# A change to a kernel

A Trainium2 kernel in Tile. Each change is traced through the code before it is run; then its result is given, and at the end why.

## The inputs

From the reference program:

~~~python
D_MODEL = 1024
BATCH = 1
SEQ = 512
DEPTH = 2
DEC_BATCH = 1
DEC_SEQ = 256
PAST_LEN = 128
HEAD_DIM = 64
N_ATT_HEADS = 8
D_ATT = N_ATT_HEADS * HEAD_DIM
D_CONV = D_MODEL - D_ATT
D_IN = 3 * D_ATT + 2 * D_CONV
CONV_KERNEL = 31
FFN_CONV_KERNEL = 3
D_FF = 2816
DILATED_PATTERNS = ((128, 1), (512, 4), (2048, 16))
N_BUCKETS = 32
REL_MAX_DIST = 1024
EPS = 1e-6
NEG = -1e30
ATT_SCALE = 1.0 / math.sqrt(HEAD_DIM)
kernel_name = "hybrid_dilated_conformer_encoder"
_drawn_inputs = setup_inputs
def setup_inputs(seed: int = 0) -> dict:
    key = jax.random.key(seed)
    ks = jax.random.split(key, 20)
    f32 = jnp.float32
    nrm = lambda k, shape, s: jax.random.normal(k, shape, f32) * s
    return {
        "x_prompt": nrm(ks[0], (BATCH, SEQ, D_MODEL), 1.0),
        "x_sample": nrm(ks[1], (DEC_BATCH, DEC_SEQ, D_MODEL), 1.0),
        "c_prompt": nrm(ks[2], (BATCH, D_MODEL), 1.0),
        "c_sample": nrm(ks[3], (DEC_BATCH, D_MODEL), 1.0),
        "rel_bias": nrm(ks[4], (N_BUCKETS, N_ATT_HEADS), 0.5),
        "norm1_g": 1.0 + nrm(ks[5], (DEPTH, D_MODEL), 0.05),
        "norm2_g": 1.0 + nrm(ks[6], (DEPTH, D_MODEL), 0.05),
        "w_ada": nrm(ks[7], (DEPTH, D_MODEL, 6 * D_MODEL), 0.5 * D_MODEL ** -0.5),
        "b_ada": nrm(ks[8], (DEPTH, 6 * D_MODEL), 0.02),
        "w_in": nrm(ks[9], (DEPTH, D_MODEL, D_IN), D_MODEL ** -0.5),
        "q_norm_g": 1.0 + nrm(ks[10], (DEPTH, HEAD_DIM), 0.05),
        "k_norm_g": 1.0 + nrm(ks[11], (DEPTH, HEAD_DIM), 0.05),
        "conv_dw_w": nrm(ks[12], (DEPTH, CONV_KERNEL, D_CONV), CONV_KERNEL ** -0.5),
        "conv_dw_b": nrm(ks[13], (DEPTH, D_CONV), 0.02),
        "conv_ln_g": 1.0 + nrm(ks[14], (DEPTH, D_CONV), 0.05),
        "conv_ln_b": nrm(ks[15], (DEPTH, D_CONV), 0.02),
        "w_out": nrm(ks[16], (DEPTH, D_MODEL, D_MODEL), D_MODEL ** -0.5),
        "w_up": nrm(ks[17], (DEPTH, D_MODEL, 2 * D_FF), D_MODEL ** -0.5),
        "ffn_dw_w": nrm(ks[18], (DEPTH, FFN_CONV_KERNEL, D_FF), FFN_CONV_KERNEL ** -0.5),
        "w_down": nrm(ks[19], (DEPTH, D_FF, D_MODEL), D_FF ** -0.5),
    }
def setup_inputs(seed=0):
    import zlib
    import numpy as np
    out = dict(_drawn_inputs(seed))
    spreads = {}
    factors = {'rel_bias': 3.025,
     'norm1_g': 4.844,
     'q_norm_g': 8.0,
     'k_norm_g': 8.0,
     'conv_dw_b': 8.0,
     'conv_ln_g': 4.951,
     'conv_ln_b': 8.0}
    for name, (base, spread) in spreads.items():
        noise = np.random.default_rng([zlib.crc32(name.encode()), seed]).standard_normal(out[name].shape)
        drawn = base * np.exp(spread * noise) if base else spread * noise
        out[name] = __import__('jax').numpy.asarray(drawn.astype(out[name].dtype))
    for name, factor in factors.items():
        out[name] = (out[name] * factor).astype(out[name].dtype)
    return out
~~~

## The kernel

This version passes the check below. Parts that the changes do not touch are left out, as marked.

~~~python
import heapq
import math
from contextlib import ExitStack
import numpy as np
import concourse.bass as bass
import concourse.tile as tile
from concourse import mybir
from concourse._compat import with_exitstack
from concourse.masks import make_identity
F32 = mybir.dt.float32
F32R = mybir.dt.float32r
AF = mybir.ActivationFunctionType
ALU = mybir.AluOpType
PSUM = bass.MemoryType.PSUM
P = 128
D = 1024
NT = 768
S0, S1 = 512, 256
GROUPS = ((0, S0), (S0, S1))
L = 2
KD = D // P
HD = 64
NH = 8
DFF = 2816
NF = DFF // P
TAPS = 31
PAD = TAPS // 2
OFF1 = S0 + PAD
UPW = NT + 3 * PAD
ACW = NT + PAD
EPS = 1e-6
BIG = 1e30
CHUNKS = (4, 4, 4, 4, 2, 4)
RAW = 5
ACT = 28
EARLY = 3.0
NEAR = 0.8
HALF = NT // 2
SEVEN = (NF + 1, 6)
SUMS_FROM = (NF, 1)
SUMS_RATE = (0.6, 0.75)
AR = 2
PAIRS = 4
ADA_MIX = (2, 20)
ADA_FFN = (4, 56)
RATES = (0.7, 0.7, 0.5, 0.8)
GAPS = (0.9, 0.9, 0.6)
AT_DELAY = (0.5, 2.5, 2.2, 2.0)
LN_DELAY = (1.6, 2.0, 1.6, 1.0)
QK_DELAY = (3.0, 2.5)
TILE_GAP = (0.8, 0.5)
SUM_DELAY = (1.0, 8.0)
SQ_DELAY = (0.0, 1.0)
LIVE = 5
NORM_ACT = True
class Times:
    def __init__(self):
        self.free = {}
        self.ready = {}
    def of(self, *aps):
        return max([self.ready.get(a.tensor.name, 0.0) for a in aps] or [0.0])
def _width(a):
    return math.prod(list(a.shape)[1:])
class Engine:
    def __init__(self, times, engine, name):
        self.t, self.e, self.name = times, engine, name
        times.free[name] = 0.0
    def cost(self, op, out, ins, kw):
        n = max(_width(out), max([_width(a) for a in ins] or [0]) if op == "tensor_reduce" else 0)
        space = any(a.space == PSUM for a in ins)
        if self.name == "DVE":
            pointer = sum(_width(a) == 1 for a in ins) > 0 and op in ("scalar_tensor_tensor",)
            rate = 0.55 if op in ("tensor_scalar", "tensor_copy", "tensor_scalar_mul") and not space and n >= 64 else 1.042
            return (n * rate + 150 + 65 * pointer + 85 * ("accum_out" in kw)) / 1e3
        if self.name == "ACT":
            fixed = 160 if space else 200
            return (n * 0.833 + fixed + 80 * (not isinstance(kw.get("scale", 1.0), float)) + 190 * ("accum_out" in kw)) / 1e3
        if self.name == "POOL":
            return 2.4 if kw.get("op") == ALU.pow else (n * 2.15 + 200) / 1e3
        return 0.0
    def __getattr__(self, op):
        f = getattr(self.e, op)
        def call(*args, par=1, **kw):
            named = [kw[k] for k in ("out", "accum_out") if isinstance(kw.get(k), bass.AP)]
            ins = [a for k, a in kw.items() if isinstance(a, bass.AP) and k not in ("out", "accum_out")]
            plain = [a for a in args if isinstance(a, bass.AP)]
            outs = named if "out" in kw else plain[:1] + named
            ins += plain if "out" in kw else plain[1:]
            r = f(*args, **kw)
            t = self.t
            start = max(t.free[self.name], t.free["PE"] + (0.2 if any(a.space == PSUM and a.tensor.name not in t.ready for a in ins) else -EARLY), t.of(*ins))
            if self.name == "PE":
                if op == "transpose":
                    d, late = 0.109, 0.2
                else:
                    m = args[2] if len(args) > 2 else kw["rhs"]
                    n = _width(m)
                    d = (n * 0.4336 + 7 if m.dtype == F32R else max(n * 1.7, 200)) / 1e3 / par
# ... lines 99 to 104 left out
            for o in outs:
                t.ready[o.tensor.name] = end
            return r
        return call
@with_exitstack
def encoder(ctx: ExitStack, tc: tile.TileContext, xT, cT, rel_bias, onehot, nlog, wada, wadaT, wada_g2, bada,
# ... lines 111 to 114 left out
    V, S, G = (Engine(times, e, n) for e, n in ((nc.vector, "DVE"), (nc.scalar, "ACT"), (nc.gpsimd, "POOL")))
    pool = lambda name, bufs, **k: ctx.enter_context(tc.tile_pool(name=name, bufs=bufs, **k))
# ... lines 117 to 119 left out
    whl = pool("whl", PAIRS)
    att = pool("att", 4)
    small = pool("small", 6)
    psum = pool("psum", 8, space=PSUM)
    dram = pool("dram", 1, space=bass.MemoryType.DRAM)
    def at(name):
        return act.tile([P, NT], F32R, tag="act", name=name)
    def af(name):
        return act.tile([P, NT], F32, tag="act", name=name)
    def wide(name, w, kind=F32):
        return act.tile([P, w], kind, tag="wide", name=name, bufs=5)
    def bank(name):
        return psum.tile([P, 512], F32, tag="ps", name=name)
    busy = [0]
    def tmp(name, held=True):
        busy[0] += held
        return att.tile([P, 512], F32, tag="sp", name=name, bufs=6)
    def st(name, n):
        return small.tile([P, n], F32, tag=f"s{n}", name=name)
# ... lines 139 to 143 left out
    done = set()
    demand = {}
    side = {"gen": None, "gap": 1.0, "acc": 0.0}
    conv_bg = {"gen": None, "rate": 0.0, "acc": 0.0}
    def after(dt, fn):
        seq[0] += 1
        heapq.heappush(due, (clock[0] + dt, seq[0], fn))
    def task(fn, *aps):
        state = []
        def run():
            if not state:
                state.append(1)
                fn()
        after(max(times.of(*aps) - clock[0], 0.0), run)
        return run
    def run_due():
        while due and due[0][0] <= clock[0] + near[0]:
            heapq.heappop(due)[2]()
    def conv_step(force=False):
        if conv_bg["gen"] is not None and (force or conv_bg["acc"] >= 0.86):
            conv_bg["acc"] -= 0.86
            if next(conv_bg["gen"], 0) == 0:
                conv_bg["gen"] = None
    def side_step():
        if side["gen"] is not None and next(side["gen"], 0) == 0:
            side["gen"] = None
    def tick(dt, main=True):
        clock[0] += dt
        times.free["PE"] = clock[0]
        run_due()
        if main:
            feed()
        if conv_bg["gen"] is not None:
            conv_bg["acc"] = min(conv_bg["acc"] + dt * conv_bg["rate"], 2.0)
            conv_step()
        if main and side["gen"] is not None:
            side["acc"] = min(side["acc"] + dt, 1.5 * side["gap"])
            if side["acc"] >= side["gap"]:
                side["acc"] -= side["gap"]
                side_step()
# ... lines 184 to 198 left out
    ident = const.tile([P, P], F32, name="ident")
    make_identity(nc, ident)
    ones = const.tile([P, 1], F32, name="ones")
    V.memset(ones, 1.0)
    mhalf = const.tile([P, 16], F32, name="mhalf")
    V.memset(mhalf, -0.5)
    sel = const.tile([P, 2], F32, name="sel")
# ... lines 206 to 209 left out
    def load_const(name, src):
        t = const.tile(list(src.shape), F32, name=name)
        nc.sync.dma_start(t, src)
        return t
    c_sb = load_const("c_sb", cT)
    sc = const.tile([P, KD, 32], F32, name="sc")
# ... lines 216 to 220 left out
    x = [const.tile([P, NT], F32, name=f"x{j}") for j in range(KD)]
# ... lines 222 to 224 left out
    def ada_items(l, kind, js):
        return [("a", l, kind, j, q) for j in js for q in range(2)]
    FIRST = [[], []]
    def layer_items(l):
# ... lines 229 to 234 left out
        for n, nk in enumerate(CHUNKS):
# ... lines 236 to 254 left out
        return [("w", a) for a in mix], ff
    def spread(items, extra, first, last):
        out, n = [], 0
        for i, it in enumerate(items):
            out.append(it)
            while n < len(extra) and i >= first + n * (last - first) / len(extra):
                out.append(extra[n])
                n += 1
        return out
# ... lines 264 to 273 left out
    def source(it):
        if it[0] == "a":
            return wada[it[3] + KD * (it[2] == 2), it[4]]
        if it[0] == "d":
            return wada_g2[it[2] - 40] if it[1] == 0 else wadaT[it[1] - 1, it[2]]
        return it[1]
# ... lines 280 to 283 left out
    def load_ahead(most=RAW):
        while len(loaded) < len(stream):
# ... lines 286 to 292 left out
            r = wraw.tile([P, 8 * P], F32, tag="raw", name=f"raw{len(loaded)}")
# ... lines 294 to 296 left out
    mod = [const.tile([P, 48, 2], F32, name=f"mod{l}") for l in range(L)]
    A = [const.tile([P, 2, KD, 2], F32, name=f"A{l}") for l in range(L)]
    opened = {}
    def ada_rows(ps, w, k0):
        for k in range(w.shape[1]):
            c = 32 * ((k0 + k) % 4)
            nc.tensor.matmul(ps[c:c + 32, :256], sc[:, k0 + k, :], w[:, k, :],
                             start=(k0 + k < 4), stop=(k0 + k >= 4), tile_position=(0, c))
        clock[0] += 0.13 * w.shape[1]
    def ada_columns(l, kind, j, ps):
        r = small.tile([P, 256], F32, tag="ar", name=f"ar{l}{kind}{j}", bufs=AR)
        S.activation(r, ps[:, :256], AF.Copy)
        def second():
            p2 = bank(f"adb{l}{kind}{j}")
            cols = (8 + j, j) if kind == 0 else (32 + j, 24 + j) if kind == 1 else (16 + 2 * j, 17 + 2 * j)
            for i, c in enumerate(cols):
                nc.tensor.matmul(p2[:, 2 * i:2 * i + 2], r[:, i * P:(i + 1) * P], sel, start=True, stop=True)
            for i, c in enumerate(cols):
                V.tensor_scalar_add(mod[l][:, c, :], p2[:, 2 * i:2 * i + 2], bada_sb[:, l, c:c + 1])
            if kind < 2:
                V.tensor_scalar(A[l][:, kind, j, :], mod[l][:, cols[0], :], 1.0, ng_sb[:, l, kind, j:j + 1],
                                        op0=ALU.add, op1=ALU.mult)
            clock[0] += 0.4
            done.add(("mod", l, kind, j))
        after(0.8, second)
    def ada(l, kind, j, q, r):
        if q == 0:
            opened[l, kind, j] = bank(f"ada{l}{kind}{j}")
        ps = opened[l, kind, j]
        ada_rows(ps, r.rearrange("p (k n) -> p k n", k=4), 4 * q)
        if q == 1:
            ada_columns(l, kind, j, ps)
    rows = {}
    def condition_rows():
        for g in range(2):
            t = rows[g] = att.tile([P, 1024], F32, tag="PT", name=f"cr{g}", bufs=3)
            for b in range(2):
                p = bank(f"cr{g}{b}")
                for k in range(4):
                    nc.tensor.transpose(p[:, k * P:(k + 1) * P], sc[:, 4 * b + k, g:g + 1].to_broadcast([P, P]), ident)
                S.activation(t[:, 512 * b:512 * b + 512], p, AF.Copy)
        rows["out"] = att.tile([P, 1024], F32, tag="PT", name="cro", bufs=3)
# ... lines 339 to 355 left out
    def consume():
# ... lines 357 to 370 left out
        else:
# ... lines 372 to 374 left out
            if it[0] == "B":
                state["live"] -= 1
                held["b"] = True
                hi, lo = (whl.tile([P, 4 * P], F32R, tag=f"{c}b", name=f"w{c}{n}", bufs=1) for c in "hl")
            else:
                hi = whl.tile([P, 8 * P], F32R, tag="hi", name=f"wh{n}")
                lo = whl.tile([P, 8 * P], F32R, tag="lo", name=f"wl{n}")
# ... lines 382 to 388 left out
    def back(freed):
        state["raws"] -= freed
        load_ahead()
# ... lines 392 to 395 left out
    def whole(n, r, hi, lo, freed=1):
# ... lines 397 to 399 left out
        else:
# ... lines 401 to 403 left out
            def low():
                if n in open_low:
                    open_low.remove(n)
                    S.activation(lo, r, AF.Copy, scale=-1.0)
                    nc.gpsimd.dma_start(out=lo, in_=r, accum_op=ALU.add)
                    state["raws"] -= freed
                    load_ahead()
            open_low.add(n)
            low_of[n] = low
            after(0.8, low)
    def in_turn(n, steps):
        left = list(steps)
        def go():
            if left:
                left.pop(0)[0]()
                if left:
                    after(max(times.of(*left[0][1]) - clock[0], 0.0), go)
        def force():
            while left:
                left.pop(0)[0]()
        low_of[n] = force
        go()
    def split(hi, lo, r):
        return [(lambda: S.activation(hi, r, AF.Copy), (r,)), (lambda: V.tensor_tensor(lo, r, hi.bitcast(F32), op=ALU.subtract), (hi,))]
    def first_block(n, r, hi, lo):
        held["a"] = r
        in_turn(n, split(hi, lo, r))
    def sums(n, r, hi, lo):
        a, g = held["a"], held["g"]
        s = held["s"] = wraw.tile([P, 8 * P], F32, tag="raw", name=f"sum{n}")
        state["raws"] += 1
        def add():
            V.tensor_tensor(s[:, :512], g[:, :512], g[:, 512:], op=ALU.add)
            V.tensor_tensor(s[:, 512:], s[:, :512], a[:, :512], op=ALU.subtract)
        held["sums"] = n
        in_turn(n, [(add, ())] + split(hi, lo, s))
    def last_block(n, r, hi, lo):
        held["last"] = n
        in_turn(n, split(hi[:, :512], lo[:, :512], held["g"][:, 512:]))
# ... lines 443 to 447 left out
        def add():
            V.tensor_tensor(g[:, :512], a[:, :512], g[:, :512], op=ALU.subtract)
            V.tensor_tensor(g[:, 512:], a[:, 512:], s[:, 512:], op=ALU.subtract)
        def freed():
            V.tensor_tensor(lo, g, hi.bitcast(F32), op=ALU.subtract)
            state["raws"] -= 3
            load_ahead()
        in_turn(n, [(add, ())] + split(hi, lo, g)[:1] + [(freed, (hi,))])
    def feed():
        if not state["hold"] and state["item"] < len(stream) and clock[0] - state["fed"] >= (1.3 if stream[state["item"]][0] in "wad" else 0.6):
            kind = stream[state["item"]][0]
            if kind in "adG" or kind == "B" and not held.get("b") or kind != "B" and state["live"] < PAIRS and len(ready) < (2 if kind == "w" and stream[state["item"] - 1][0] in "wad" else 4):
                consume()
    def unit():
        while not ready:
            consume()
        u = ready.pop(0)
        if u[2] in low_of:
            low_of.pop(u[2])()
        return u[:2]
    def release(n=1):
        state["live"] -= n
    def kslices(u):
        return [(u[0][:, k * P:(k + 1) * P], u[1][:, k * P:(k + 1) * P]) for k in range(8)]
    def three(ps, wh, wl, xh, xl, first, last):
        nc.tensor.matmul(ps, wl, xh, start=first, stop=False)
        nc.tensor.matmul(ps, wh, xl, start=False, stop=False)
        nc.tensor.matmul(ps, wh, xh, start=False, stop=last)
    def span(g):
        o, w = GROUPS[g]
        return slice(o, o + w)
    def product(units, xs, name, keys=None):
        out = [[], []]
        for g, (o, w) in enumerate(GROUPS):
            pss = [bank(f"{name}_{i}{g}")[:, :w] for i in range(len(units))]
            n = len(units[0])
            for k in range(n):
                if keys:
                    wait((*keys, k, g))
                for ps, u in zip(pss, units):
                    three(ps, *u[k], xs[k][0][:, span(g)], xs[k][1][:, span(g)], k == 0, k == n - 1)
                    tick(3 * (w / 2400 + 0.003))
            out[g] = pss
        return [[out[0][i], out[1][i]] for i in range(len(units))]
    def rowcast(r, n, name):
        p = bank(name)
        for i in range(n):
            nc.tensor.transpose(p[:, i * P:(i + 1) * P], r[:, i:i + 1].to_broadcast([P, P]), ident)
        return p
    def rstd(p, n, scale, name):
        v = st(name + "v", 16)
        V.tensor_scalar(v[:, :n], p, scale, EPS, op0=ALU.mult, op1=ALU.add)
        r = st(name + "r", 16)
        G.tensor_tensor(r[:, :n], v[:, :n], mhalf[:, :n], op=ALU.pow)
        return r
    def square_sums(l, h, g, hs):
        o, w = GROUPS[g]
        n = w // P
        tag = f"{l}{h}{g}"
        held = {}
        def add(j):
            sq = tmp(f"sq{tag}{j}", False)
            S.activation(sq[:, :w], x[j][:, span(g)], AF.Square)
            after(SQ_DELAY[1], lambda: gather(j, sq))
        def gather(j, sq):
            if j > 0:
                V.tensor_tensor(sq[:, :w], held["sq"][:, :w], sq[:, :w], op=ALU.add)
            held["sq"] = sq
            if j == KD - 1:
                after(SUM_DELAY[g], sums)
        def sums():
            p = bank(f"ns{tag}")
            for i in range(n):
                nc.tensor.matmul(p[:, i:i + 1], held["sq"][:, i * P:(i + 1) * P], ones, start=True, stop=True)
            clock[0] += 0.2 * n
            r = rstd(p[:, :n], n, 1.0 / D, f"n{tag}")
            after(0.9, lambda: cast(r))
        def cast(r):
            rb = rowcast(r, n, f"nb{tag}")
            clock[0] += 0.11 * n
            for j in range(KD):
                after(0.3 + TILE_GAP[g] * j, lambda j=j: tile_of(j, rb))
        def tile_of(j, rb):
            if hs[j] is None:
                hs[j] = (at(f"h{l}{h}_{j}h"), at(f"h{l}{h}_{j}l"))
            wait(("mod", l, h, j))
            modulate(l, h, j, (g,), hs[j], (rb[:, :w],), G)
        return add
    def modulate(l, h, j, groups, h2, rb, lo_engine):
        parts = []
        for g, r in zip(groups, rb):
            w = GROUPS[g][1]
            t = tmp(f"t{l}{h}{j}{g}", False)[:, :w]
            V.tensor_tensor(t, x[j][:, span(g)], r, op=ALU.mult)
            V.tensor_scalar(t, t, A[l][:, h, j, g:g + 1], mod[l][:, 24 * h + j, g:g + 1], op0=ALU.mult, op1=ALU.add)
            parts.append((t, h2[0][:, span(g)], h2[1][:, span(g)]))
        for t, hi, lo in parts:
            S.activation(hi, t, AF.Copy)
        for t, hi, lo in parts:
            lo_engine.tensor_tensor(lo, t, hi.bitcast(F32), op=ALU.subtract)
        for g in groups:
            done.add(("h", l, h, j, g))
    def accumulate(l, gate, ot, g, ps):
        V.scalar_tensor_tensor(x[ot][:, span(g)], ps, mod[l][:, gate + ot, g:g + 1], x[ot][:, span(g)],
                                       op0=ALU.mult, op1=ALU.add)
    def part(l, gate, xs, name):
        nk = len(xs)
        for q in range(nk):
            u = kslices(unit())
            for i in range(8 // nk):
                ot = q * (8 // nk) + i
                (ps,) = product([u[i * nk:(i + 1) * nk]], xs, f"{name}_{ot}")
                for g in range(2):
                    accumulate(l, gate, ot, g, ps[g])
            release()
    def last_part(l, gate, xs, name, nxt, need=None):
        us = []
        for g, (o, w) in enumerate(GROUPS):
            if need:
                wait((need, g))
            add = nxt and square_sums(*nxt[:2], g, nxt[2])
            for ot in range(KD):
                if g == 0 and ot % 2 == 0:
                    us.append(kslices(unit()))
                ps = bank(f"{name}_{ot}{g}")[:, :w]
                for k in range(4):
                    three(ps, *us[ot // 2][4 * (ot % 2) + k], xs[k - 4][0][:, span(g)], xs[k - 4][1][:, span(g)], k == 0, k == 3)
                    tick(3 * (w / 2400 + 0.003))
                accumulate(l, gate, ot, g, ps)
                if nxt:
                    after(SQ_DELAY[0], lambda add=add, ot=ot: add(ot))
                else:
                    nc.sync.dma_start(yT[:, ot, span(g)], x[ot][:, span(g)])
                if g == 1 and ot % 2:
                    release()
    def setup():
        c = {}
        c["qkg"] = qkg_sb
        c["cw"] = load_const("cw_sb", conv_w)
        c["cv"] = load_const("cv_sb", conv_v)
        c["fw"] = load_const("fw_sb", ffn_w)
        qs = const.tile([P, L], F32, name="qs_sb")
        V.tensor_scalar_mul(qs, c["qkg"][:, :, 0], -1.0 / math.sqrt(HD))
        c["qs"] = qs
        return c
    bt = dram.tile([NH, 1024], F32, name="bt")
    def bias_by_distance():
        rb_sb = const.tile([32, NH], F32, name="rb_sb")
        nc.sync.dma_start(rb_sb, rel_bias)
        for b in range(2):
            oh = af(f"oh{b}")
            nl = af(f"nl{b}")
            nc.sync.dma_start(oh[:32, :512], onehot[:, b * 512:(b + 1) * 512])
            nc.sync.dma_start(nl[:NH, :512], nlog[:, b * 512:(b + 1) * 512])
            def half(b=b, oh=oh, nl=nl):
                p = bank(f"bt{b}")
                nc.tensor.matmul(p[:NH, :], rb_sb, oh[:32, :512], start=True, stop=True)
                V.scalar_tensor_tensor(nl[:NH, :512], p[:NH, :], -1.0, nl[:NH, :512], op0=ALU.mult, op1=ALU.add)
                nc.sync.dma_start(bt[:, b * 512:(b + 1) * 512], nl[:NH, :512])
            after(12.0 + b, half)
    tables = []
    def bias_table(l, h):
        t = att.tile([P, 896], F32, tag="G", name=f"G{l}_{h}", bufs=3)
        a = bt[h:h + 1, :]
        nc.sync.dma_start(t, bass.AP(tensor=a.tensor, offset=a.offset, ap=[[1, P], [1, 896]]))
        tables.append(t)
    def backward(a):
        (ps, pn), (fs, fn) = a.ap
        return bass.AP(tensor=a.tensor, offset=a.offset + fs * (fn - 1), ap=[[ps, pn], [-fs, fn]])
    def mixer(l, K, hs, nxt):
# ... lines 618 to 620 left out
        qT = [None] * 4
        kT = [None] * 4
        vt = [None] * 4
        key = ("h", l, 0)
        def gate_tile(i, pv, pg):
            up[i] = wide(f"up{l}_{i}", UPW)
            nc.gpsimd.memset(up[i][:, 0:PAD], 0.0)
            nc.gpsimd.memset(up[i][:, PAD + S0:OFF1 + PAD], 0.0)
            nc.gpsimd.memset(up[i][:, UPW - PAD:UPW], 0.0)
            for g, (o, w) in enumerate(GROUPS):
                sg = tmp(f"sg{l}{i}{g}", False)
                S.activation(sg[:, :w], pg[g], AF.Sigmoid)
                o2 = PAD + (OFF1 if g else 0)
                V.tensor_tensor(up[i][:, o2:o2 + w], pv[g], sg[:, :w], op=ALU.mult)
            done.add(("up", i))
# ... lines 636 to 649 left out
        def mean(i):
            p = bank(f"lm{l}{i}")
            for c in range(6):
                o = c * P if c < 4 else OFF1 + (c - 4) * P
                nc.tensor.matmul(p[:, c:c + 1], acc[i][:, o:o + P], ones, start=True, stop=True)
            clock[0] += 1.1
            if i == 0:
                V.tensor_scalar_mul(mu[:, :6], p[:, :6], 1.0 / 512)
            else:
                V.scalar_tensor_tensor(mu[:, :6], p[:, :6], 1.0 / 512, mu[:, :6], op0=ALU.mult, op1=ALU.add)
            if i == 3:
                after(0.4, lambda: centre(0))
        def centre(g):
# ... lines 663 to 667 left out
            sq = []
            def one(i):
                if i < 4:
                    z = acc[i][:, o2:o2 + w]
                    V.tensor_tensor(z, z, mb[:, :w], op=ALU.subtract)
                    sq.append(tmp(f"ls{l}{g}{i}", False))
                    S.activation(sq[i][:, :w], z, AF.Square)
                if i > 1:
                    V.tensor_tensor(sq[i - 1][:, :w], sq[i - 2][:, :w], sq[i - 1][:, :w], op=ALU.add)
                if i < 4:
                    after(LN_DELAY[0] * n / 4, lambda: one(i + 1))
                else:
                    after(LN_DELAY[1], lambda: variance(g, sq[3]))
            one(0)
        def variance(g, sq):
            o, w = GROUPS[g]
            n = w // P
            p2 = bank(f"lv{l}{g}")
            for a in range(n):
                nc.tensor.matmul(p2[:, a:a + 1], sq[:, a * P:(a + 1) * P], ones, start=True, stop=True)
            r = rstd(p2[:, :n], n, 1.0 / 512, f"lr{l}{g}")
            clock[0] += 0.2 * n
            if g == 0:
                after(0.5, lambda: centre(1))
            after(LN_DELAY[2], lambda: scale_shift(g, r))
        def scale_shift(g, r):
# ... lines 694 to 700 left out
            zs = [a[:, o2:o2 + w] for a in acc]
            def one(i):
                if i < 4:
                    if cat[4 + i] is None:
                        cat[4 + i] = (at(f"cch{l}{i}"), at(f"ccl{l}{i}"))
                    z = zs[i]
                    V.tensor_tensor(z, z, rb[:, :w], op=ALU.mult)
                    S.activation(z, z, AF.Silu, scale=K["cv"][:, l, 1, i:i + 1], bias=K["cv"][:, l, 2, i:i + 1])
                    S.activation(cat[4 + i][0][:, span(g)], z, AF.Copy)
                if i > 0:
                    hi, lo = cat[3 + i]
                    V.tensor_tensor(lo[:, span(g)], zs[i - 1], hi[:, span(g)].bitcast(F32), op=ALU.subtract)
                if i < 4:
                    after(LN_DELAY[3] * w / S0, lambda: one(i + 1))
                else:
                    done.add(("conv", g))
            one(0)
        def tokens(hh, name, evacuate):
            us = [unit() for _ in range(2)]
            us = [(a.rearrange("p (k n) -> p k n", k=4), b.rearrange("p (k n) -> p k n", k=4)) for a, b in us]
            for pr in range(3):
                ps = bank(f"{name}{l}{hh}{pr}")
                for a in range(2):
                    sl = slice((2 * pr + a) * P, (2 * pr + a + 1) * P)
                    for k in range(KD):
                        three(ps[:, a * 256:(a + 1) * 256], hs[k][0][:, sl], hs[k][1][:, sl],
                              us[k // 4][0][:, k % 4, :], us[k // 4][1][:, k % 4, :], k == 0, k == KD - 1)
                        tick(0.33)
                evacuate(pr, ps)
            release(2)
        def values(hh):
            for hp in (2 * hh, 2 * hh + 1):
                vt[hp] = af(f"v{l}_{hp}")
            def evacuate(pr, ps):
                for i in range(2):
                    S.activation(vt[2 * hh + i][:, pr * 256:(pr + 1) * 256].rearrange("p (a n) -> p a n", a=2),
                                         ps.rearrange("p (a n) -> p a n", a=2)[:, :, i * P:(i + 1) * P], AF.Copy)
            tokens(hh, "v", evacuate)
            done.add(("v", hh))
        def qk(hh, t):
            dst = (qT, kT)[t]
            for hp in (2 * hh, 2 * hh + 1):
                dst[hp] = af(f"{'qk'[t]}T{l}_{hp}")
            gain = K["qs"][:, l:l + 1] if t == 0 else K["qkg"][:, l, 1:2]
            def evacuate(pr, ps):
# ... lines 746 to 749 left out
                def moments():
                    ss = st(f"hs{tag}", 16)
                    V.tensor_reduce(out=ss[:, :8], in_=heads(sq), op=ALU.add, axis=mybir.AxisListType.X)
                    busy[0] -= 1
                    r = rstd(ss[:, :8], 8, 1.0 / HD, f"hr{tag}")
                    after(QK_DELAY[0], lambda: scale(r))
                def scale(r):
                    qn = tmp(f"hn{tag}")
                    V.tensor_tensor(heads(qn), heads(ps), r[:, :8].unsqueeze(2).to_broadcast([P, 8, HD]), op=ALU.mult)
                    after(QK_DELAY[1], lambda: turn(qn))
                def turn(qn):
                    pt = bank(f"hb{tag}")
                    for a in range(2):
                        for i in range(2):
                            nc.tensor.transpose(pt[:, i * 256 + a * P:i * 256 + (a + 1) * P],
                                                qn[:, a * 256 + i * P:a * 256 + (i + 1) * P], ident)
                    clock[0] += 0.45
                    busy[0] -= 1
                    for i in range(2):
                        S.activation(dst[2 * hh + i][:, pr * 256:(pr + 1) * 256], pt[:, i * 256:(i + 1) * 256],
                                             AF.Copy, scale=gain)
                    if pr == 2:
                        done.add(("qk"[t], hh))
                after(0.6, moments)
            tokens(hh, "qk"[t], evacuate)
        def attention():
            steps = [(hp, g, qh, s, qi) for hp in range(4) for g, (o, w) in enumerate(GROUPS) for qh in range(w // 256)
                     for s in range(2) for qi in range(2)]
            live = [0]
            pts = {}
            for n in range(3):
                bias_table(l, n)
            base = len(tables) - 3
            last = {}
            for n, (hp, g, qh, s, qi) in enumerate(steps):
                last[2 * hp + s] = n
            def start(n):
                hp, g, qh, s, qi = steps[n]
                o, w = GROUPS[g]
                i = 2 * qh + qi
                nk = w // P
                tag = f"{l}{hp}{g}{i}{s}"
                ps = bank(f"s{tag}")
                nc.tensor.matmul(ps[:, :w], qT[hp][64 * s:64 * s + 64, o + i * P:o + (i + 1) * P],
                                 kT[hp][64 * s:64 * s + 64, o:o + w], start=True, stop=True)
                hold = {}
                nm = st(f"nm{tag}", 1)
                den = small.tile([P, 1], F32, tag="den", name=f"den{tag}")
                def soft():
                    sp = hold["sp"] = tmp(f"sp{tag}")
                    B = tables[base + 2 * hp + s]
                    c0 = 384 - P * i
                    V.tensor_tensor_reduce(out=sp[:, :w], in0=ps[:, :w], in1=backward(B[:, 896 - c0 - w:896 - c0]),
                                                   op0=ALU.add, op1=ALU.min, scale=1.0, scalar=3e38, accum_out=nm)
                    S.activation(sp[:, :w], sp[:, :w], AF.Exp, scale=-1.0, bias=nm, accum_out=den)
                    if last[2 * hp + s] == n and 2 * hp + s + 3 < NH:
                        bias_table(l, 2 * hp + s + 3)
                    after(AT_DELAY[1], normal)
                def normal():
                    sp = hold["sp"]
                    V.reciprocal(den, den)
                    if NORM_ACT:
                        S.activation(sp[:, :w], sp[:, :w], AF.Copy, scale=den)
                    else:
                        V.tensor_scalar_mul(sp[:, :w], sp[:, :w], den)
                    after(AT_DELAY[2], turn)
                def turn():
                    sp = hold["sp"]
                    busy[0] -= 1
                    if qi == 0:
                        pts[hp, g, qh, s] = att.tile([P, 4, 256], F32, tag="PT", name=f"PT{tag}", bufs=3)
                    PT = pts[hp, g, qh, s]
                    pt = bank(f"tp{tag}")
                    for kt in range(nk):
                        nc.tensor.transpose(pt[:, kt * P:(kt + 1) * P], sp[:, kt * P:(kt + 1) * P], ident)
                    S.activation(PT[:, :nk, qi * P:(qi + 1) * P], pt[:, :w].rearrange("p (k q) -> p k q", k=nk), AF.Copy)
                    clock[0] += 0.11 * nk
                    live[0] -= 1
                    if s == 1 and qi == 1:
                        after(AT_DELAY[3], values_)
                def values_():
                    po = bank(f"o{tag}")
                    for kt in range(nk):
                        for s_ in range(2):
                            nc.tensor.matmul(po[64 * s_:64 * s_ + 64, :256],
                                             vt[hp][:, o + kt * P:o + (kt + 1) * P][:, HD * s_:HD * s_ + HD],
                                             pts[hp, g, qh, s_][:, kt, :], start=(kt == 0), stop=(kt == nk - 1), skip_group_check=True)
                    clock[0] += 0.45 * nk
                    if cat[hp] is None:
                        cat[hp] = (at(f"cah{l}{hp}"), at(f"cal{l}{hp}"))
                    hi, lo = cat[hp]
                    sl = slice(o + qh * 256, o + (qh + 1) * 256)
                    S.activation(hi[:, sl], po[:, :256], AF.Copy)
                    V.tensor_tensor(lo[:, sl], po[:, :256], hi[:, sl].bitcast(F32), op=ALU.subtract)
                    if g == 1:
                        done.add(("att", hp))
                live[0] += 1
                tick(0.86 * w / 512, False)
                after(AT_DELAY[0], soft)
            for n, (hp, g, qh, s, qi) in enumerate(steps):
                while not {("q", hp // 2), ("k", hp // 2), ("v", (hp - 1) // 2 if hp else 0)} <= done or live[0] >= LIVE or busy[0] > 3:
                    yield 1
                start(n)
                yield 1
        for k in list(done):
            if k[0] in ("up", "q", "k", "v", "att", "conv"):
                done.discard(k)
        conv_bg["gen"] = conv_taps()
        conv_bg["rate"] = RATES[0]
        if l == 0:
            us = [kslices(ready.pop(0)[:2]) for _ in range(3)]
            ada_first(1)
            r = [[bank(f"c0_{i}{g}")[:, :w] for g, (o, w) in enumerate(GROUPS)] for i in range(3)]
            for k in range(KD):
                if k + 2 < KD:
                    ada_first(k + 2)
                else:
                    state["hold"] = False
                if k + 1 < KD:
                    after(0.3, lambda k=k: first_tile(k + 1, rb0))
                wait((*key, k, 1))
                for i in range(3):
                    for g, (o, w) in enumerate(GROUPS):
                        three(r[i][g], *us[i][k], hs[k][0][:, span(g)], hs[k][1][:, span(g)], k == 0, k == KD - 1)
                        tick(3 * (w / 2400 + 0.003))
            release(3)
            gate_tile(0, r[0], r[1])
# ... lines 877 to 879 left out
            gate_tile(1, pv, pg)
            after(4.0, bias_by_distance)
        else:
            us = [kslices(unit()) for _ in range(2)]
# ... lines 884 to 897 left out
        conv_bg["rate"] = RATES[2]
        side["gap"] = GAPS[0]
        qk(1, 0)
        qk(1, 1)
        side["gap"] = GAPS[1]
        values(1)
        side["gap"] = GAPS[2]
        wait(("att", 0), ("att", 1))
        part(l, 16, cat[0:2], f"pa{l}")
        wait(("att", 2), ("att", 3))
        conv_bg["rate"] = RATES[3]
        part(l, 16, cat[2:4], f"pb{l}")
        wait(("conv", 0))
        last_part(l, 16, cat, f"pc{l}", nxt, "conv")
    def ffn(l, K, hs, nxt):
        key = ("h", l, 1)
        def hidden(f, ua, ug):
            gc = af(f"gc{l}_{f}")
            hi, lo = at(f"hh{l}_{f}"), at(f"hl{l}_{f}")
            for g, (o, w) in enumerate(GROUPS):
                z = gc[:, o:o + w]
                w0, w1, w2 = (K["fw"][:, l, f, t:t + 1] for t in range(3))
                S.activation(z, ug[g], AF.Copy, scale=w1)
                V.scalar_tensor_tensor(z[:, 1:], ug[g][:, :w - 1], w0, z[:, 1:], op0=ALU.mult, op1=ALU.add)
                V.scalar_tensor_tensor(z[:, :w - 1], ug[g][:, 1:], w2, z[:, :w - 1], op0=ALU.mult, op1=ALU.add)
# ... lines 923 to 928 left out
        def column(k, c):
            sl = slice(c * HALF, (c + 1) * HALF)
            return hs[k][0][:, sl], hs[k][1][:, sl]
        def token_sums():
            def home(i):
                if i < 5:
                    return wide(f"ts{l}_{i}", NT, F32R)
                if i < 8:
                    return att.tile([P, NT], F32R, tag="G", name=f"ts{l}_{i}", bufs=3)
                if i < 11:
                    return att.tile([P, NT], F32R, tag="PT", name=f"ts{l}_{i}", bufs=3)
                return None
            def keep(i, k, t):
                b = home(4 * i + k)
                if b is None:
                    hi, lo = (att.tile([P, 512], F32R, tag="sp", name=f"ts{l}_{c}", bufs=6)[:, :HALF] for c in "hl")
                else:
                    hi, lo = b[:, :HALF], b[:, HALF:]
                blocks[i, k] = (hi, lo)
                S.activation(hi, t, AF.Copy)
                V.tensor_tensor(lo, t, hi.bitcast(F32), op=ALU.subtract)
            def minus(p, q, name):
                t, u = (tmp(f"{c}{name}", False)[:, :HALF] for c in "tu")
                V.tensor_tensor(t, p[0].bitcast(F32), q[0].bitcast(F32), op=ALU.subtract)
                yield 1
                V.tensor_tensor(u, p[1].bitcast(F32), q[1].bitcast(F32), op=ALU.subtract)
                yield 1
                V.tensor_tensor(t, t, u, op=ALU.add)
                yield 1
                return t
# ... lines 959 to 982 left out
            def high():
                S.activation(to[0], t, AF.Copy)
                waiting.append(task(low, to[0]))
            def low():
                V.tensor_tensor(to[1], t, to[0].bitcast(F32), op=ALU.subtract)
                if k < 3:
                    last_sums(k + 1)
            waiting.append(task(high, t))
        def seven(f):
            tag = f"{l}_{f}"
            def add(ps, u, half, xs, first):
                for k in range(4):
                    b = slice((4 * half + k) * P, (4 * half + k + 1) * P)
                    for m, (p, q) in enumerate(((1, 0), (0, 1), (0, 0))):
                        nc.tensor.matmul(ps, u[p][:, b], xs[k][q], start=first and k == 0 and m == 0, stop=k == 3 and m == 2,
                                         skip_group_check=True)
                    tick(3 * (HALF / 2400 + 0.003))
# ... lines 1000 to 1006 left out
            def into(to, bank_, plus):
                if plus is None:
                    S.activation(to, bank_, AF.Copy)
                else:
                    V.tensor_tensor(to, bank_, plus, op=ALU.add)
            def scaled(g):
                c, w = GROUPS[g]
                z = tmp(f"gz{tag}{g}", False)[:, :w]
                o["gz", g] = z
                S.activation(z, o["gv"][:, c:c + w], AF.Copy, scale=w1)
                chain(f"t{g}", lambda: taps(g), z)
            def taps(g):
                c, w = GROUPS[g]
                z, gv = o["gz", g], o["gv"]
                V.scalar_tensor_tensor(z[:, 1:], gv[:, c:c + w - 1], w0, z[:, 1:], op0=ALU.mult, op1=ALU.add)
                V.scalar_tensor_tensor(z[:, :w - 1], gv[:, c + 1:c + w], w2, z[:, :w - 1], op0=ALU.mult, op1=ALU.add)
                chain(f"e{g}", lambda: gelu(g), z)
            def gelu(g):
                S.activation(o["gz", g], o["gz", g], AF.Gelu_apprx_tanh)
            tail = []
            def chain(name, fn, *aps):
                tail.append(task(fn, *aps))
            def settle():
                while tail:
                    tail.pop(0)()
            def times_gelu():
                settle()
                for g, (c, w) in enumerate(GROUPS):
                    V.tensor_tensor(o["av"][:, c:c + w], o["av"][:, c:c + w], o["gz", g], op=ALU.mult)
            def ends():
                hi, lo = at(f"hh{tag}"), at(f"hl{tag}")
                S.activation(hi, o["av"], AF.Copy)
                G.tensor_tensor(lo, o["av"], hi.bitcast(F32), op=ALU.subtract)
                o["out"] = (hi, lo)
            def written(*names):
                for n in names:
                    times.ready[o[n].tensor.name] = clock[0] + 0.25
            def first():
                o["x"], o["y"], o["z"] = (bank(f"{c}{tag}")[:, :HALF] for c in "xyz")
                o["a"] = unit()
                add(o["x"], o["a"], 0, b11, True)
                written("x")
                o["av"] = af(f"av{tag}")
                o["s1"] = task(lambda: into(o["av"][:, left], o["x"], None), o["x"])
            def second():
                add(o["y"], o["a"], 1, b21, True)
                release()
                written("y")
                o["s1"]()
                o["c11"] = task(lambda: into(o["av"][:, left], o["y"], o["av"][:, left]), o["y"])
            def third():
                o["s"] = unit()
                o["s1"]()
                add(o["x"], o["s"], 1, t2, False)
                written("x")
                o["s2"] = task(lambda: into(o["av"][:, right], o["x"], None), o["x"])
# ... lines 1063 to 1071 left out
                def both():
                    into(o["gv"][:, left], o["x"], None)
                    o["c22"] = task(lambda: into(o["gv"][:, right], o["z"], o["gv"][:, left]), o["gv"])
                o["s3"] = task(both, o["x"])
            def fifth():
                while waiting:
                    waiting.pop(0)()
                o["c11"]()
                add(o["y"], o["b"], 0, t4, True)
                held["b"] = False
                written("y")
                o["s3"]()
                o["c22"]()
                o["c21"] = task(lambda: into(o["gv"][:, left], o["y"], o["gv"][:, left]), o["y"])
            def sixth():
                o["c22"]()
                add(o["z"], o["r"], 1, b22, False)
                release()
                written("z")
                o["c21"]()
                for g in range(2):
                    scaled(g)
                o["c12"] = task(lambda: into(o["av"][:, right], o["z"], o["av"][:, right]), o["z"])
            def last():
                o["c12"]()
                def one():
                    times_gelu()
                    o["e2"] = task(ends, o["av"])
                o["e1"] = task(one, *[o["gz", g] for g in range(2)], o["av"])
            def out():
                o["e1"]()
                o["e2"]()
                return o["out"]
# ... lines 1105 to 1108 left out
        waiting = []
        def finish(n, i, last):
            nonlocal pend, hid
            nk = CHUNKS[n]
            if i == (nk if n == len(CHUNKS) - 1 else 1) - 1 and pend:
                part(l, 40, [h() for h in pend], f"pd{l}_{n}")
            hid.append(last)
            if i == nk - 1:
                pend, hid = hid, []
        before = None
        for n, nk in enumerate(CHUNKS):
# ... lines 1120 to 1165 left out
    def load_first(n):
        while len(first) < min(KD, n):
            j = len(first)
            parts = []
            for q, (k0, k1) in enumerate(((0, 3), (3, 6), (6, 8))):
                t = af(f"ad0{j}{q}").rearrange("p (k n) -> p k n", k=3)
                nc.sync.dma_start(t[:, :k1 - k0, :], wada0[j, k0:k1].rearrange("k p n -> p k n"))
                parts.append((t[:, :k1 - k0, :], k0))
            first.append(parts)
    def ada_first(j):
        load_first(j + 5)
        ps = bank(f"ada00{j}")
        for t, k0 in first[j]:
            ada_rows(ps, t, k0)
        ada_columns(0, 0, j, ps)
# ... lines 1181 to 1203 left out
    def first_tile(j, rb):
        wait(("mod", 0, 0, j))
        hs[j] = (at(f"h00_{j}h"), at(f"h00_{j}l"))
        modulate(0, 0, j, range(2), hs[j], [rb[:, span(g)] for g in range(2)], V)
# ... lines 1208 to 1212 left out
    K = setup()
# ... lines 1214 to 1219 left out
def _bucket(rel):
    n = -rel
    half = 16
    ret = (n < 0).astype(np.int32) * half
    n = np.abs(n)
    max_exact = half // 2
    large = max_exact + (np.log(np.maximum(n, 1) / max_exact) / np.log(1024 / max_exact)
                         * (half - max_exact)).astype(np.int32)
    large = np.minimum(large, half - 1)
    return (ret + np.where(n < max_exact, n, large)).astype(np.int32)
def _distance_constants():
    d = 511 - np.arange(1024)
    onehot = np.zeros((32, 1024), np.float32)
    onehot[_bucket(d), np.arange(1024)] = 1.0
    count = np.zeros(1024, np.int64)
    for window, dil in ((128, 1), (512, 4), (2048, 16)):
        count += (d % dil == 0) & (np.abs(d) <= (window // (2 * dil)) * dil)
    nlog = np.where(count > 0, -np.log(np.maximum(count, 1)), BIG).astype(np.float32)
    return onehot, np.ascontiguousarray(np.broadcast_to(nlog, (NH, 1024)))
def _tiles(w, nk, nn):
    l, k, n = w.shape
    w = w.reshape(l, k // (P * nk), nk, P, n // nn, nn)
    return np.ascontiguousarray(w.transpose(0, 4, 1, 3, 2, 5)).reshape(l, n // nn, k // (P * nk), P, nk * nn)
def _parts(w, chunks):
    out, k0 = [], 0
    for nk in chunks:
        no = 8 // nk
        c = w[:, k0 * P:(k0 + nk) * P].reshape(L, nk, P, nk, no, P)
        out.append(c.transpose(0, 3, 2, 4, 1, 5).reshape(L, nk, P, 8 * P))
        k0 += nk
    return np.ascontiguousarray(np.concatenate(out, 1))
# ... lines 1251 to 1291 left out
def kernel(**inputs):
# ... lines 1293 to 1296 left out
    for name, a in _layout(inputs).items():
        arrays[f"in_{name}"] = a
        args.append(nc.dram_tensor(f"in_{name}", a.shape, mybir.dt.from_np(a.dtype), kind="ExternalInput").ap())
    args.append(nc.dram_tensor("out_y", (P, KD, NT), F32, kind="ExternalOutput").ap())
# ... lines 1301 to 1306 left out
~~~

## The check

Each version is built for the chip and then run in the instruction-level simulator with its race detector on. The run must end, and the outputs must be finite and agree with the reference within bounds. A version can fail by a data race, a semaphore race, a deadlock, NaN or inf, wrong values, a read of memory that it has not written, or a refusal by the build. The simulator fills memory that was never written with NaN and refuses most reads of bytes that still belong to an earlier tile. Tile gives a tile its slot at its first write; tiles of one tag take their slots in the order in which the code first writes them, while other ready work may be reordered; a deadlock over slots is found when the kernel is built.

## Change 1, to the kernel above

~~~diff
--- before.py
+++ after.py
@@ -44,15 +44,19 @@
 ADA_MIX = (2, 20)
 ADA_FFN = (4, 56)
 RATES = (0.7, 0.7, 0.5, 0.8)
-GAPS = (0.9, 0.9, 0.6)
+GAPS = (1.2, 1.2, 0.8)
 AT_DELAY = (0.5, 2.5, 2.2, 2.0)
 LN_DELAY = (1.6, 2.0, 1.6, 1.0)
 QK_DELAY = (3.0, 2.5)
 TILE_GAP = (0.8, 0.5)
-SUM_DELAY = (1.0, 8.0)
+SUM_DELAY = (1.0, 6.0)
 SQ_DELAY = (0.0, 1.0)
-LIVE = 5
+LIVE = 4
 NORM_ACT = True
+TABLES = 3
+PTS = 3
+AT_STEP = 0.6
+BUSY = 3
 class Times:
     def __init__(self):
         self.free = {}
@@ -539,7 +543,10 @@
             w = GROUPS[g][1]
             t = tmp(f"t{l}{h}{j}{g}", False)[:, :w]
             V.tensor_tensor(t, x[j][:, span(g)], r, op=ALU.mult)
-            V.tensor_scalar(t, t, A[l][:, h, j, g:g + 1], mod[l][:, 24 * h + j, g:g + 1], op0=ALU.mult, op1=ALU.add)
+            if lo_engine is G and j % 2 == 1:
+                S.activation(t, t, AF.Identity, scale=A[l][:, h, j, g:g + 1], bias=mod[l][:, 24 * h + j, g:g + 1])
+            else:
+                V.tensor_scalar(t, t, A[l][:, h, j, g:g + 1], mod[l][:, 24 * h + j, g:g + 1], op0=ALU.mult, op1=ALU.add)
             parts.append((t, h2[0][:, span(g)], h2[1][:, span(g)]))
         for t, hi, lo in parts:
             S.activation(hi, t, AF.Copy)
@@ -773,25 +780,36 @@
                 after(0.6, moments)
             tokens(hh, "qk"[t], evacuate)
         def attention():
-            steps = [(hp, g, qh, s, qi) for hp in range(4) for g, (o, w) in enumerate(GROUPS) for qh in range(w // 256)
-                     for s in range(2) for qi in range(2)]
+            steps = [(hp, g, qh, qi) for hp in range(4) for g, (o, w) in enumerate(GROUPS) for qh in range(w // 256)
+                     for qi in range(2)]
             live = [0]
             pts = {}
-            for n in range(3):
+            for n in range(TABLES):
                 bias_table(l, n)
-            base = len(tables) - 3
+            base = len(tables) - TABLES
             last = {}
-            for n, (hp, g, qh, s, qi) in enumerate(steps):
-                last[2 * hp + s] = n
+            for n, (hp, g, qh, qi) in enumerate(steps):
+                last[hp] = n
             def start(n):
-                hp, g, qh, s, qi = steps[n]
+                hp, g, qh, qi = steps[n]
+                o, w = GROUPS[g]
+                i = 2 * qh + qi
+                nk = w // P
+                tag = f"{l}{hp}{g}{i}"
+                banks = [bank(f"s{tag}{s}") for s in range(2)]
+                for s in range(2):
+                    nc.tensor.matmul(banks[s][:, :w], qT[hp][64 * s:64 * s + 64, o + i * P:o + (i + 1) * P],
+                                     kT[hp][64 * s:64 * s + 64, o:o + w], start=True, stop=True)
+                for s in range(2):
+                    live[0] += 1
+                    one(n, s, banks[s])
+                tick(0.9 * w / 512, False)
+            def one(n, s, ps):
+                hp, g, qh, qi = steps[n]
                 o, w = GROUPS[g]
                 i = 2 * qh + qi
                 nk = w // P
                 tag = f"{l}{hp}{g}{i}{s}"
-                ps = bank(f"s{tag}")
-                nc.tensor.matmul(ps[:, :w], qT[hp][64 * s:64 * s + 64, o + i * P:o + (i + 1) * P],
-                                 kT[hp][64 * s:64 * s + 64, o:o + w], start=True, stop=True)
                 hold = {}
                 nm = st(f"nm{tag}", 1)
                 den = small.tile([P, 1], F32, tag="den", name=f"den{tag}")
@@ -802,8 +820,8 @@
                     V.tensor_tensor_reduce(out=sp[:, :w], in0=ps[:, :w], in1=backward(B[:, 896 - c0 - w:896 - c0]),
                                                    op0=ALU.add, op1=ALU.min, scale=1.0, scalar=3e38, accum_out=nm)
                     S.activation(sp[:, :w], sp[:, :w], AF.Exp, scale=-1.0, bias=nm, accum_out=den)
-                    if last[2 * hp + s] == n and 2 * hp + s + 3 < NH:
-                        bias_table(l, 2 * hp + s + 3)
+                    if last[hp] == n and 2 * hp + s + TABLES < NH:
+                        bias_table(l, 2 * hp + s + TABLES)
                     after(AT_DELAY[1], normal)
                 def normal():
                     sp = hold["sp"]
@@ -817,7 +835,7 @@
                     sp = hold["sp"]
                     busy[0] -= 1
                     if qi == 0:
-                        pts[hp, g, qh, s] = att.tile([P, 4, 256], F32, tag="PT", name=f"PT{tag}", bufs=3)
+                        pts[hp, g, qh, s] = att.tile([P, 4, 256], F32, tag="PT", name=f"PT{tag}", bufs=PTS)
                     PT = pts[hp, g, qh, s]
                     pt = bank(f"tp{tag}")
                     for kt in range(nk):
@@ -843,11 +861,9 @@
                     V.tensor_tensor(lo[:, sl], po[:, :256], hi[:, sl].bitcast(F32), op=ALU.subtract)
                     if g == 1:
                         done.add(("att", hp))
-                live[0] += 1
-                tick(0.86 * w / 512, False)
-                after(AT_DELAY[0], soft)
-            for n, (hp, g, qh, s, qi) in enumerate(steps):
-                while not {("q", hp // 2), ("k", hp // 2), ("v", (hp - 1) // 2 if hp else 0)} <= done or live[0] >= LIVE or busy[0] > 3:
+                after(AT_DELAY[0] + AT_STEP * s, soft)
+            for n, (hp, g, qh, qi) in enumerate(steps):
+                while not {("q", hp // 2), ("k", hp // 2), ("v", (hp - 1) // 2 if hp else 0)} <= done or live[0] + 2 > LIVE or busy[0] > BUSY:
                     yield 1
                 start(n)
                 yield 1
~~~

### Trace

1. The diff, hunk by hunk.
- Constants: `GAPS`, `SUM_DELAY[1]` and `LIVE` (5 to 4) change; `TABLES = 3`, `PTS = 3`, `AT_STEP = 0.6`, `BUSY = 3` are new.
- `modulate`: for odd `j` on the `G` path the scale and shift of `t` (tag "sp") move from VectorE to a ScalarE `Identity`, reading `A` and `mod`.
- `attention` head: `steps` loses `s`; `last` is keyed by `hp`; `start(n)` takes two "ps" banks and issues both score matmuls, then calls `one(n, s, banks[s])`.
- `soft`: the next `bias_table` (tag "G", three slots) is loaded when `last[hp] == n`.
- `turn`: "PT" has `bufs=PTS`, still 3.
- Tail: `soft` is delayed by `AT_DELAY[0] + AT_STEP * s`; the gate becomes `live[0] + 2 > LIVE`.

2. The `Identity` activation. It computes `func(scale * in + bias)` = `t * A + mod`, the same as `op0=ALU.mult, op1=ALU.add`. Both scalars are `[P, 1]` fp32 slices in SBUF, which the Trainium skill, ScalarE: Activation LUTs, allows as pointer operands; it also puts identity in every table set. `tile_of` runs `wait(("mod", l, h, j))` first, and in layer 0 `second()` adds that key after writing `mod` and `A`. The ScalarE neighbour `S.activation(hi, t, AF.Copy)` reads the same tile `t`, a dependency that Tile tracks. No fault here.

3. The paired score matmuls. `banks[0]` takes rows 0:64 of `qT[hp]` and `kT[hp]`, `banks[1]` rows 64:128. Do two row tiles write one bank? The Trainium skill, PSUM — Partial Sum Buffer, forbids that, but `[bank(f"s{tag}{s}") for s in range(2)]` makes two tiles of 512 fp32, one full bank each, both live. Each matmul has `start=True, stop=True`. Closed by that line.

4. Bias tables, slot by slot. There are 4 × (4 + 2) = 24 steps, six per `hp`; `last[0] = 5`, `last[1] = 11`, `last[2] = 17`, `last[3] = 23`. G0, G1, G2 are loaded first. In step 5, `soft` for `s=0` reads G0 for the last time and then loads G3; `s=1` reads G1 and loads G4. Step 11 loads G5, G6; step 17 loads G7 (`4 + 3 < 8`), and `5 + 3 < 8` is false. Each load follows the last read of the table whose slot it takes.

5. Is `tables[base + 2 * hp + s]` present and in head order? Step 6 needs indices 2 and 3. Index 3 is appended at time t5 + 0.5, index 4 at t5 + 1.1, in that order. Step 6, `s=1`, reads at t6 + 1.1, later than t5 + 0.5. Step 12, `s=1`, needs index 5, appended by step 11, `s=0`. The indices match the heads.

6. The gate. `live[0] + 2 > LIVE` lets a step start when `live` is 0, 1 or 2, so two steps are in flight. `live` falls only in `turn`. A step n+2 therefore starts once two of the four `turn` calls of steps n and n+1 have been written.

7. "PT" lifetimes before the change. The order per quarter was (s0,q0), (s0,q1), (s1,q0), (s1,q1). `values_` reads both tiles and is written 2.0 after the last `turn`. In the next quarter the first `turn` takes the third slot; the second new tile comes two steps later. Only that fourth tile needs `values_` written first.

8. "PT" lifetimes after the change. Quarter A is steps n (`qi=0`) and n+1 (`qi=1`); PTa0 and PTa1 are first written in the two `turn` calls of step n. Step n+2 has `qi == 0` and first writes PTb0 and PTb1 about 0.6 apart. PTb0 takes the third slot. PTb1 needs PTa0 released, so it needs the `values_` matmuls of quarter A, written at turn(n+1, s1) + `AT_DELAY[3]` = +2.0. The question is whether turn(n+2, s1) is written before that.

9. Times by hand. A `turn` falls at start + 0.5 + 0.6·s + 2.5 + 2.2 = 5.2 (s0) or 5.8 (s1), plus drift. Start at t0 = 0; step 1 follows after `tick(0.9)` and `GAPS[0] = 1.2` of main ticks, t1 ≈ 2.1. Turns: step 0 at 5.2, 5.8; step 1 at 7.3, 7.9; `values_` A at 9.9. Step 2 starts near 5.8; its turns come near 11.0 and 11.6, after 9.9. The first quarter is safe.

10. A middle trip. In general `values_` A is at t(n+1) + 7.8 and turn(n+2, s1) at t(n+2) + 5.8, so safety needs t(n+2) − t(n+1) > 2.0. The starts come in pairs: t2 ≈ t0 + 5.8 + lag, t3 ≈ t1 + 5.8 + lag. The short gap lies between `qi=0` and `qi=1` of one quarter, the long gap, about 3.5 to 4, between quarters. Six steps per `hp` is even, so the parity holds. A stall for `("q", 1)`, `("k", 1)` or `("v", ...)` ends at the start of an `hp`, where `qi=0`, and restores this phase. The lags can drift the phase, and `busy[0] > BUSY` can hold a `qi=1` step back: four `sp` tiles held make `busy` 4, but the gate opens only with `live` at 2, so the `qk` tiles must add two more.

11. If the order does flip, what follows? ScalarE's copy into PTb1 waits for the release of PTa0, which waits for the `values_` matmuls. Those need a bank `po`, PTa0, PTa1 and `vt[hp]`, all written earlier. The tag order binds "PT" tiles among themselves and "ps" tiles among themselves. `po` comes after `tp` of step n+2, s1, whose transposes need only a bank and `sp`. That `tp` bank is held until the blocked copy runs. A deadlock could come if all eight banks were held by blocked work: `tp`, up to two score banks, `tokens` banks awaiting ScalarE. It is possible, not shown.

12. "sp", "s1" and "den" have six slots each. At most four attention chains are live against five before, so `nm`, `den` and `sp` ask for less. Score banks held at once are at most four, and they are freed at `soft`. The last step, 23, adds `("att", 3)` in `values_` under `g == 1`, where only `qh=0` exists.

13. `vt[hp]` for `hp=2` is gated only by `("v", 0)`, yet `values_` reads `vt[2]`, created in `values(1)`. Steps 12 and 13 need `("k", 1)`, added about 6 after `qk(1, 1)` ends, inside `values(1)`. The last columns of `vt[2]` that group 0 reads, 256:512, are evacuated after `pr=1`, 2 × 16 × 0.33 ≈ 10.6 into `values(1)`. `values_` comes at 6 + 2.1 + 7.8 ≈ 16 or later. Written before read.

14. `SUM_DELAY[1]` from 8.0 to 6.0 moves `sums`, hence `rb` and the group 1 `tile_of` calls, earlier; consumers use `wait((*keys, k, g))`. `wait`, `near`, `consume` and `conv_taps` are left out, so exact times cannot be formed.

15. Weighing. No fault is certain. The riskiest new access is the first write of PTb1 with three "PT" slots; the gate `live[0] + 2 > LIVE` spaces it behind `values_` on the traced times. A slot deadlock at build is the remaining risk. The forecast is a pass.

Verdict before the run: it passes the check (chance of passing: 62 in 100).

### Result

The version read memory that it had not written, or went out of bounds.

~~~text
RuntimeError: Attempt to read data for sbuf tensor v0_2_2788 (id: 388) accessed memory that's potentially conflicting with
  - v0_0_1131 (line 132, id: 175)
~~~

## Trying a fix

The message says a read of `v0_2` met bytes of its slot that still belong to `v0_0`; both come from `af`. `v0_2` is `vt[2]`, filled by `values(1)` in three evacuations of 256 columns. The gate for `hp=2` asks for `("v", (2 - 1) // 2)`, that is `("v", 0)`, so nothing makes `values_` follow `values(1)`. Step 13 excused this with 10.6 of projection ticks before column 512 is filled, but score ticks, transposes and `values_` add to the same clock without advancing the projection. The change's paired `start` and new `steps` bring `values_` forward; group 0 likely reads columns 256:512 unwritten. A repair must order every `vt[hp]` read after its writes. Waiting inside `values_` would hold "PT" tiles, so the step gate is the place.

~~~diff
--- before.py
+++ after.py
@@ -864,5 +864,5 @@
                 after(AT_DELAY[0] + AT_STEP * s, soft)
             for n, (hp, g, qh, qi) in enumerate(steps):
-                while not {("q", hp // 2), ("k", hp // 2), ("v", (hp - 1) // 2 if hp else 0)} <= done or live[0] + 2 > LIVE or busy[0] > BUSY:
+                while not {("q", hp // 2), ("k", hp // 2), ("v", hp // 2)} <= done or live[0] + 2 > LIVE or busy[0] > BUSY:
                     yield 1
                 start(n)
~~~

`values` adds `("v", hh)` only after `tokens` has issued all three evacuations, so every read of `vt[2]` now follows its writes; the other heads keep their gates. No tile or slot is added, and `cat[2]` is first written later, when `hs` is no longer read. The new risk is the shifted order of "act", "PT" and "ps" first writes, with more attention left to the left-out `wait`. `hp=3` already waited for `("v", 1)`, so that weighs little. Chance of passing: 82 in 100.

The patched version passed the check.

The pass confirms that ordering `hp=2` behind `("v", 1)` ends the failure; the patched version was not run on a chip. It cures the fault with more order than needed: scores and softmax do not read `vt[2]`, yet the step gate holds them back too, so their overlap with `values(1)` is given up. The columns 256:512 were not named by the message, and the change's other hunks were not tested alone.

## Why change 1 failed

The rule comes from the code and the message: a matmul traced before the evacuation has no earlier write to wait for, and the simulator refuses its read of bytes that still belong to an earlier tile. The same gate stands in the kernel before the change, where only timing protected it: `values_` followed four starts, at about 13.3, against 9.9 after two (hand figures). A chip would multiply stale values and give wrong output.

The trace in hindsight. Step 13 saw the loose gate and closed it by setting 16 against 10.6, as if both ran on one scale. The 10.6 (32 × 0.33 = 10.56) counts only the ticks of `tokens`; the 16 is `clock`. The side work in between takes 3 × 0.9 in `start` (step 14 also starts before that `values_`, as step 2 does in step 9) and 3 × 0.44 in attention's `turn`, about 4.0 of the 5.4 margin. Work in left-out lines, such as `conv_taps` and `consume`, may take more. The fourth `turn` and the last `qk` `turn` advance `clock` before the next link is timed, so they move that link too.

`run_due` fires at `clock[0] + near[0]`; the lines that set `near` are left out. No printed line of the failing version tests `("v", 1)` for `hp=2`, so the step could not be closed.

Step 11 counts `vt[hp]` among what is "all written earlier", which is false for `vt[2]`. Step 15 ranked PTb1 first, but no slot deadlock appeared in the failing or the patched version.

To carry over. When a change moves a deferred reader such as `values_`, or the writes of its tile, check that program order, a callback that the writer starts or a `done` key, not an estimated time, places the reader after every write of the bytes it reads. A margin means something only if both times include everything that advances `clock` and any early firing.
